# Rebalancing the late adaLN modulation tiles across the attention and output-projection steps, with reordered square sums and a later modulation matmul

A Trainium2 kernel in raw Bass, reviewed for correctness before it was run.

## The reference

~~~python
import jax, jax.numpy as jnp
from jax import lax
import numpy as np
D_MODEL = 1024
BATCH = 1
SEQ = 512
DEPTH = 1
D_MIX = D_MODEL
CONV_CH = D_MIX // 2
CONV_GROUPS = 8
CONV_K = 3
ATT_HEADS = 8
ATT_W = D_MIX - CONV_CH
HEAD_DIM = ATT_W // ATT_HEADS
Q_BLOCK = 128
PROJ_COLS = 3 * CONV_CH + 3 * ATT_W + ATT_HEADS
PEER_HEADS = 8
N_KEYS = 128
N_EXPERTS = N_KEYS * N_KEYS
PEER_TOPK = 16
D_KEY = 256
TOKEN_CHUNK = 128
EPS = 1e-6
kernel_name = "hymba_conv_fox_peer_adaln_block"
def rms_norm(x, g):
    xf = x.astype(jnp.float32)
    y = xf * lax.rsqrt(jnp.mean(xf * xf, axis=-1, keepdims=True) + EPS)
    return (y * g.astype(jnp.float32)).astype(x.dtype)
def modulate(h, shift, scale):
    return h * (1 + scale[:, None, :]) + shift[:, None, :]
def short_gated_conv(conv_b, conv_c, conv_h, conv_w):
    z = conv_c * conv_h
    kern = conv_w.reshape(CONV_K, 1, CONV_CH)
    zc = lax.conv_general_dilated(z, kern, window_strides=(1,), padding=[(CONV_K - 1, 0)],
                                  dimension_numbers=('NWC', 'WIO', 'NWC'),
                                  feature_group_count=CONV_CH)
    return conv_b * zc
def forgetting_attention(q, k, v, log_f):
    _, S_, _, hd = q.shape
    Ft = jnp.cumsum(log_f, axis=1).transpose(0, 2, 1)
    scale = hd ** -0.5
    outs = []
    for i in range(S_ // Q_BLOCK):
        st = i * Q_BLOCK
        en = st + Q_BLOCK
        logits = jnp.einsum('bqhd,bkhd->bhqk', q[:, st:en], k[:, :en]) * scale
        bias = Ft[:, :, st:en, None] - Ft[:, :, None, :en]
        mask = jnp.arange(en)[None, :] <= jnp.arange(st, en)[:, None]
        logits = jnp.where(mask, logits + bias, -jnp.inf)
        p = jax.nn.softmax(logits, axis=-1)
        outs.append(jnp.einsum('bhqk,bkhd->bqhd', p, v[:, :en]))
    return jnp.concatenate(outs, axis=1)
def peer_ffn(h, w_q, sk1, sk2, eu, ev):
    B_, S_, D = h.shape
    q = (h @ w_q).astype(jnp.float32).reshape(B_, S_, PEER_HEADS, 2, D_KEY // 2)
    s1 = jnp.einsum('bshd,nd->bshn', q[..., 0, :], sk1.astype(jnp.float32))
    s2 = jnp.einsum('bshd,nd->bshn', q[..., 1, :], sk2.astype(jnp.float32))
    v1, i1 = lax.top_k(s1, PEER_TOPK)
    v2, i2 = lax.top_k(s2, PEER_TOPK)
    cand_s = (v1[..., :, None] + v2[..., None, :]).reshape(B_, S_, PEER_HEADS, PEER_TOPK * PEER_TOPK)
    cand_i = (i1[..., :, None] * N_KEYS + i2[..., None, :]).reshape(B_, S_, PEER_HEADS, PEER_TOPK * PEER_TOPK)
    top_s, pos = lax.top_k(cand_s, PEER_TOPK)
    eidx = jnp.take_along_axis(cand_i, pos, axis=-1)
    g = jax.nn.softmax(top_s, axis=-1)
    n_chunks = (B_ * S_) // TOKEN_CHUNK
    hc = h.reshape(n_chunks, TOKEN_CHUNK, D)
    ic = eidx.reshape(n_chunks, TOKEN_CHUNK, PEER_HEADS * PEER_TOPK)
    gc = g.reshape(n_chunks, TOKEN_CHUNK, PEER_HEADS * PEER_TOPK)
    def chunk(args):
        ht, it, gt = args
        u = eu[it]
        a = jax.nn.gelu(jnp.einsum('ckd,cd->ck', u, ht).astype(jnp.float32), approximate=False) * gt
        return jnp.einsum('ck,ckd->cd', a.astype(ht.dtype), ev[it])
    out = lax.map(chunk, (hc, ic, gc))
    return out.reshape(B_, S_, D)
def setup_inputs(seed: int = 0) -> dict:
    key = jax.random.key(seed)
    ks = jax.random.split(key, 17)
    nrm = jax.random.normal
    f32 = jnp.float32
    return {
        "x": nrm(ks[0], (BATCH, SEQ, D_MODEL), f32),
        "c": nrm(ks[1], (BATCH, D_MODEL), f32),
        "w_ada": nrm(ks[2], (DEPTH, D_MODEL, 6 * D_MODEL), f32) * (0.5 * D_MODEL ** -0.5),
        "b_ada": 0.01 * nrm(ks[3], (DEPTH, 6 * D_MODEL), f32),
        "norm1_g": 1.0 + 0.02 * nrm(ks[4], (DEPTH, D_MODEL), f32),
        "w_in": nrm(ks[5], (DEPTH, D_MODEL, PROJ_COLS), f32) * D_MODEL ** -0.5,
        "b_fgate": jax.random.uniform(ks[6], (DEPTH, ATT_HEADS), f32, 1.0, 4.0),
        "conv_w": nrm(ks[7], (DEPTH, CONV_K, CONV_CH), f32) * CONV_K ** -0.5,
        "q_norm_g": 1.0 + 0.02 * nrm(ks[8], (DEPTH, HEAD_DIM), f32),
        "k_norm_g": 1.0 + 0.02 * nrm(ks[9], (DEPTH, HEAD_DIM), f32),
        "w_out": nrm(ks[10], (DEPTH, D_MIX, D_MODEL), f32) * D_MIX ** -0.5,
        "norm2_g": 1.0 + 0.02 * nrm(ks[11], (DEPTH, D_MODEL), f32),
        "w_peer_q": nrm(ks[12], (DEPTH, D_MODEL, PEER_HEADS * D_KEY), f32) * D_MODEL ** -0.5,
        "sub_keys_1": nrm(ks[13], (DEPTH, N_KEYS, D_KEY // 2), f32) * (D_KEY // 2) ** -0.5,
        "sub_keys_2": nrm(ks[14], (DEPTH, N_KEYS, D_KEY // 2), f32) * (D_KEY // 2) ** -0.5,
        "expert_u": nrm(ks[15], (DEPTH, N_EXPERTS, D_MODEL), f32) * D_MODEL ** -0.5,
        "expert_v": nrm(ks[16], (DEPTH, N_EXPERTS, D_MODEL), f32) * 0.5,
    }
def reference(x, c, w_ada, b_ada, norm1_g, w_in, b_fgate, conv_w, q_norm_g, k_norm_g,
              w_out, norm2_g, w_peer_q, sub_keys_1, sub_keys_2, expert_u, expert_v):
    B_, S_, _ = x.shape
    cuts = [CONV_CH, 2 * CONV_CH, 3 * CONV_CH, 3 * CONV_CH + ATT_W,
            3 * CONV_CH + 2 * ATT_W, 3 * CONV_CH + 3 * ATT_W]
    for l in range(DEPTH):
        mod = jax.nn.silu(c) @ w_ada[l] + b_ada[l]
        sh1, sc1, g1, sh2, sc2, g2 = jnp.split(mod, 6, axis=-1)
        h = modulate(rms_norm(x, norm1_g[l]), sh1, sc1)
        p = h @ w_in[l]
        cb, cc, ch, q, k, v, fg = jnp.split(p, cuts, axis=-1)
        y_conv = short_gated_conv(cb, cc, ch, conv_w[l])
        q = rms_norm(q.reshape(B_, S_, ATT_HEADS, HEAD_DIM), q_norm_g[l]).astype(jnp.float32)
        k = rms_norm(k.reshape(B_, S_, ATT_HEADS, HEAD_DIM), k_norm_g[l]).astype(jnp.float32)
        v = v.reshape(B_, S_, ATT_HEADS, HEAD_DIM).astype(jnp.float32)
        log_f = jax.nn.log_sigmoid((fg + b_fgate[l]).astype(jnp.float32))
        y_att = forgetting_attention(q, k, v, log_f).reshape(B_, S_, ATT_W).astype(x.dtype)
        y = jnp.concatenate([y_conv, y_att], axis=-1) @ w_out[l]
        x = x + g1[:, None, :] * y
        h2 = modulate(rms_norm(x, norm2_g[l]), sh2, sc2)
        y2 = peer_ffn(h2, w_peer_q[l], sub_keys_1[l], sub_keys_2[l], expert_u[l], expert_v[l])
        x = x + g2[:, None, :] * y2
    return x
_drawn_inputs = setup_inputs
def setup_inputs(seed=0):
    import zlib
    import numpy as np
    out = dict(_drawn_inputs(seed))
    spreads = {}
    factors = {'b_ada': 3.659,
     'norm1_g': 4.715,
     'q_norm_g': 64.0,
     'k_norm_g': 64.0,
     'norm2_g': 39.632,
     'b_fgate': 16.799}
    for name, (base, spread) in spreads.items():
        noise = np.random.default_rng([zlib.crc32(name.encode()), seed]).standard_normal(out[name].shape)
        drawn = base * np.exp(spread * noise) if base else spread * noise
        out[name] = __import__('jax').numpy.asarray(drawn.astype(out[name].dtype))
    for name, factor in factors.items():
        out[name] = (out[name] * factor).astype(out[name].dtype)
    return out
~~~

## The kernel before

This version passed the check below.

Parts that the change does not touch are left out, as marked.

~~~python
from contextlib import ExitStack
import concourse.bass as bass
from concourse import mybir
F32 = mybir.dt.float32
F32R = mybir.dt.float32r
BF16 = mybir.dt.bfloat16
U32 = mybir.dt.uint32
ALU = mybir.AluOpType
ACT = mybir.ActivationFunctionType
AX = mybir.AxisListType
P = 128
D = 1024
T = 512
DK = D // P
TT = T // P
HEADS = 8
HD = 64
CT = 4
TOPK = 16
NK = 128
PH = 8
EPS = 1e-6
LOWEST = -3.0e38
MASKED = -1.0e30
RING = 4
LINE = 1024
AREA = 107 * 1024 + 256
C_V, C_Q, C_CONV, C_OUT, C_PEER, C_U, C_E = 0, 4, 12, 24, 32, 48, 176
ADA = 48
LATE_PARTS = (2, 4, 5, 3)
HEAD_TILES = (0, 3, 3, 2, 3, 3, 2, 2)
OUT_TILES = (2, 2, 2, 2, 2, 2, 2, 0)
ADA_RING = 2
ADA_LATE = len(LATE_PARTS) * DK
QUARTERS = 4
QW = D // QUARTERS
ADA_SUMMED = 6
SQ_RING = 4
TOK_GROUP = 8
TOK_BLOCK = 32
GROUP = 4
HALF = T // 2
PAIR = TT // 2
ROWS = 8
SPLIT = D // 2
COEFS = 4
COEF_RING = 8
BEHIND = 5
AHEAD = 2
DENSE_ORDER = (4, 5, 6, 7, 0, 1, 2, 3)
TURNED_ORDER = (0, 1, 3, 2)
POOL_LO = 2
PAIRED = 2
U_A2, U_T, U_B, U_C = 31, 33, 36, 100
BODY_CHUNKS = 16
BODY_GROUPS = 8
GROUPS = HALF // TOK_GROUP
BLOCKS = HALF // TOK_BLOCK
TAKE_GROUPS = 8
SCORE_RING = 3
DECAY_RING = 4
SM_C, SM_BADA, SM_G1, SM_G2, SM_CW, SM_GQ, SM_GK, SM_BF = 0, 8, 56, 64, 72, 84, 85, 86
SM_N = SM_BF + 1
def build(nc, x_t, small, w_fg, sub_keys, w_ada, w_front, out_t):
    gelu_dram = nc.dram_tensor("gelu_spill", (PAIR, P, NK // RING, RING * P), F32).ap()
    decay_dram = nc.dram_tensor("decay_rows", (HEADS, T), F32).ap()
    gate_dram = nc.dram_tensor("gate_spill", (NK // GROUP, P, BLOCKS, GROUP * TOK_BLOCK), F32).ap()
    with ExitStack() as ctx:
        def sb(name, shape, dt):
            return ctx.enter_context(nc.sbuf_tensor(name, shape, dt))
        def sem(name):
            return ctx.enter_context(nc.semaphore(name))
        mod = sb("mod", [P, ADA], F32)
        stat = sb("stat", [P, 2, 4, TT], F32)
        gs = sb("gs", [P, 2, DK], F32)
        ident = sb("ident", [P, P], F32)
        ones = sb("ones", [P, P], F32)
        head_ones = sb("head_ones", [P, P], F32)
        keys = sb("keys", [P, 2, NK], F32)
        iota_key = sb("iota_key", [P, NK], F32)
        identb = sb("identb", [P, P], BF16)
        maskb = sb("maskb", [P, P], BF16)
        raw = sb("raw", [P, RING, D], F32)
        whi = sb("whi", [P, RING, D], F32R)
        wlo = sb("wlo", [P, RING, D], F32R)
        xt = sb("xt", [P, DK, T], F32)
        ahi = sb("ahi", [P, DK, T], F32R)
        alo = sb("alo", [P, DK, T], F32R)
        area = nc.sbuf_base
        assert area % LINE == 0, area
        sb("area_tiles", [P, AREA // 4], F32)
        sm = sb("sm", [P, SM_N], F32)
        silu = sb("silu", [P, 3, DK], F32)
        gqs = sb("gqs", [P, 1], F32)
        eps = sb("eps", [P, 1], F32)
        root_scratch = sb("root_scratch", [P, 1], F32)
        iota_slot = sb("iota_slot", [P, TOPK], F32)
        def at(name, kib, shape, dt):
            n = 4 if dt != BF16 else 2
            for d in shape[1:]:
                n *= d
            assert area + kib * 1024 + n <= area + AREA, (name, area, kib, n)
            return nc.alloc_sbuf_tensor_at(name, shape, dt, offset=int(area + kib * 1024))
        ada1 = at("ada1", 0, [P, 2 * DK, D], F32)
        adasum1 = at("adasum1", 66, [P, QUARTERS, 2 * QW], F32)
        wfg = at("wfg", 60, [P, D], F32)
        wfg_hi = at("wfg_hi", 0, [P, D], F32R)
        wfg_lo = at("wfg_lo", 4, [P, D], F32R)
        fz = at("fz", 56, [HEADS, 6, T], F32)
        qsq_hi = at("qsq_hi", 8, [P, 2, T], F32R)
        qsq_lo = at("qsq_lo", 12, [P, 2, T], F32R)
        head_ones_r = at("head_ones_r", 16, [P, P], F32R)
        yhi = at("yhi", 0, [P, DK, T], F32R)
        ylo = at("ylo", 16, [P, DK, T], F32R)
        q_of = [at(f"q_of{h}", (32, 34, 36, 38, 81.25, 101.25, 103.25, 105.25)[h], [P, T], F32) for h in range(HEADS)]
        kn = at("kn", 40, [P, CT, T], F32)
        vt = at("vt", 48, [P, TT, T], F32)
        probs = [[at(f"probs{b}_{q}", 56 + 5 * b + q * (q + 1) / 4, [P, (q + 1) * P], F32) for q in range(TT)]
                 for b in range(2)]
        probs_t = [at(f"probs_t{k}", 66 + (0, 2, 3.5, 4.5)[k], [P, T - k * P], F32) for k in range(TT)]
        decay = at("decay", 71, [P, DECAY_RING, T], F32)
        zbuf = at("zbuf", 79, [P, T + 2], F32)
        neg_f = at("neg_f", 68, [HEADS, T], F32)
        sq = at("sq", 85.25, [P, 2, T], F32)
        sq4 = at("sq4", 85.25, [P, SQ_RING, T], F32)
        std = at("std", 91.25, [P, 2, T], F32)
        rstd = at("rstd", 95.25, [P, T], F32)
        hraw = at("hraw", 97.25, [P, 2, T], F32)
        hfull = at("hfull", 101.25, [P, 2, T], F32)
        sq2 = at("sq2", 56, [P, 2, T], F32)
        sqsum = at("sqsum", 60, [P, T], F32)
        diag = at("diag", 62, [P, TT, P], F32)
# ... lines 133 to 182 left out
        ps = ctx.enter_context(nc.psum_tensor("ps", [P, 8, 512], F32))
# ... lines 184 to 196 left out
        BANK = D // 2
# ... lines 198 to 308 left out
        QK_BANKS = (0, 1, 2, 7)
# ... lines 310 to 317 left out
        def head_tiles(h):
            return range(sum(HEAD_TILES[:h]), sum(HEAD_TILES[:h + 1]))
        def out_tiles(j):
            first = sum(HEAD_TILES) + sum(OUT_TILES[:j])
            return range(first, first + OUT_TILES[j])
        def lo_parts(n, k):
            return (alo_first_ready, alo_ready)[n], k + 1
# ... lines 325 to 766 left out
        def _(dve):
# ... lines 768 to 776 left out
            v.tensor_tensor(silu[:, 0, :], sm[:, SM_C:SM_C + DK], silu[:, 2, :], ALU.mult).then_inc(silu_ready, 1)
            def add_square(k):
                dve.wait_ge(sq_ready, DK + k + 1)
                if k == 0:
# ... lines 781 to 812 left out
            def ada_term(total, k, tile, ready, so_far):
                if k == 0:
                    v.tensor_scalar(total, tile, silu[:, 0, 0:1], None, ALU.mult).then_inc(ready, 1)
                else:
                    v.scalar_tensor_tensor(total, tile, silu[:, 0, k:k + 1], so_far, ALU.mult, ALU.add).then_inc(ready, 1)
            def take_mod(n, done, bank=7):
                first = LATE_PARTS[n] * DK
                dve.wait_ge(adasum_done, done)
                v.tensor_tensor(mod[:, first:first + DK], ps[:, bank, first:first + DK],
                                sm[:, SM_BADA + first:SM_BADA + first + DK], ALU.add).then_inc(mod_ready, 1)
            def pair_squares(i):
# ... lines 824 to 876 left out
            dve.drain()
            v.tensor_tensor_scan(neg_f[:, :], fz[:, 1, :], fz[:, 0, :], 0.0, ALU.mult, ALU.add)\
             .then_inc(neg_f_ready, 1)
            def head_squares_lo(i):
                if i >= 2:
                    dve.wait_ge(qss_ready, i - 1)
                dve.wait_ge(qsq_hi_ready, i + 1)
                v.tensor_tensor(qsq_lo[:, i % 2, :], sq[:, i % 2, :], qsq_hi[:, i % 2, :].bitcast(F32), ALU.subtract)\
                 .then_inc(qsq_lo_ready, 1)
            def head_normed(i):
                dve.drain()
                dve.wait_ge(qstd_ready, i + 1)
                v.reciprocal(rstd[:, :], std[:, i % 2, :])
                dve.drain()
                if i >= CT:
                    v.scalar_tensor_tensor(kn[:, i % CT, :], ps[:, QK_BANKS[i % 4], :], sm[:, SM_GK:SM_GK + 1], rstd[:, :],
                                           ALU.mult, ALU.mult).then_inc(qk_ready, 1)
                    return
                for b in range(2):
                    own = slice(b * HD, (b + 1) * HD)
                    last = v.scalar_tensor_tensor(q_of[2 * i + b][own, :], ps[own, QK_BANKS[i % 4], :], gqs[own, :],
                                                  rstd[own, :], ALU.mult, ALU.mult)
                last.then_inc(qk_ready, 1)
            for i in range(2 * CT):
                head_squares_lo(i)
                if i >= 1:
                    head_normed(i - 1)
            head_normed(2 * CT - 1)
            def conv_part(n):
                i = n // 3
                if n % 3 == 1:
                    dve.wait_ge(cgate_ready, i + 1)
                    dve.wait_ge(chunk_used, C_CONV + n + 1)
                    v.tensor_tensor(zbuf[:, 2:T + 2], ps[:, conv_bank(n), :], cgate[:, :], ALU.mult).then_inc(z_ready, 1)
                    dve.drain()
                    w = [sm[:, SM_CW + 3 * i + k:SM_CW + 3 * i + k + 1] for k in range(3)]
                    v.tensor_scalar(taps[:, :], zbuf[:, 0:T], w[0], None, ALU.mult)
                    for k in (1, 2):
                        dve.drain()
                        v.scalar_tensor_tensor(taps[:, :], zbuf[:, k:T + k], w[k], taps[:, :], ALU.mult, ALU.add)
                    dve.drain()
                elif n % 3 == 2:
                    dve.wait_ge(chunk_used, C_CONV + n + 1)
                    v.tensor_tensor(yconv[:, :], ps[:, conv_bank(n), :], taps[:, :], ALU.mult).then_inc(yconv_ready, 1)
            def conv_lo(n):
                i = n // 3
                if n % 3 == 2:
                    dve.wait_ge(yconv_hi, i + 1)
                    v.tensor_tensor(ylo[:, i, :], yconv[:, :], yhi[:, i, :].bitcast(F32), ALU.subtract)\
                     .then_inc(yconv_lo, 1)
            def ada_late(tiles):
                for a in tiles:
                    if a % DK == 0 and DK <= a < 3 * DK:
                        dve.wait_ge(adasum_done, a // DK)
                    dve.wait_ge(ada2_in[a % ADA_RING], 16 * (a // ADA_RING + 1))
                    dve.drain()
                    total = adasum2[:, :] if a < 3 * DK else ada_late_so_far
                    ada_term(adasum3[:, :] if a == ADA_LATE - 1 else total, a % DK, ada2[:, a % ADA_RING, :], ada2_used, total)
            def heads_lo(pair):
                k = CT + pair
                dve.wait_ge(att_hi, pair + 1)
                v.tensor_tensor(ylo[:, k, :], ps[:, 6, :], yhi[:, k, :].bitcast(F32), ALU.subtract)\
                 .then_inc(att_lo, 1)
            for h in range(HEADS + 1):
                b = h % 2
                if h < HEADS:
                    dve.wait_ge(decay_in[h % DECAY_RING], 16 * (h // DECAY_RING + 1))
                    if h >= 2:
                        dve.wait_ge(pt_done, 4 * (h - 1))
                    for q in range(TT):
                        n = (q + 1) * P
                        dve.wait_ge(logits_done, 4 * h + q + 1)
                        v.tensor_tensor_reduce(out=probs[b][q][:, :], in0=ps[:, 2 + q % 2, 0:n], in1=decay[:, h % DECAY_RING, 0:n],
                                               scale=1.0, scalar=LOWEST, op0=ALU.add, op1=ALU.max,
                                               accum_out=stat[:, b, 0, q:q + 1]).then_inc(logits_taken, 1)
                    dve.drain()
                    v.tensor_scalar(stat[:, b, 1, :], stat[:, b, 0, :], -1.0, None, ALU.mult).then_inc(max_ready, 1)
                if h >= 3 and h % 2 == 1:
                    heads_lo(h // 2 - 1)
                for n in chunks_to_take(h):
                    conv_part(n)
                if h < HEADS:
                    dve.wait_ge(exp_ready, 4 * h + 4)
                    v.reciprocal(stat[:, b, 3, :], stat[:, b, 2, :])
                    dve.drain()
                    for q in range(TT):
                        last = v.tensor_scalar(probs[b][q][:, :], probs[b][q][:, :], stat[:, b, 3, q:q + 1], None,
                                               ALU.mult)
                    last.then_inc(probs_ready, 1)
                for n in chunks_to_take(h):
                    conv_lo(n)
                if h < HEADS:
                    ada_late(head_tiles(h))
            heads_lo(CT - 1)
            for n in range(2):
                take_mod(n, 2)
            dve.drain()
            v.scalar_tensor_tensor(gs[:, 1, :], mod[:, 4 * DK:5 * DK], 1.0, sm[:, SM_G2:SM_G2 + DK],
                                   ALU.add, ALU.mult)
            for j in range(DK):
                dve.wait_ge(chunk_used, C_OUT + j + 1)
                v.scalar_tensor_tensor(xt[:, j, :], ps[:, j % 2, :], sh(2, j), xt[:, j, :], ALU.mult, ALU.add)\
                 .then_inc(x_updated, 1)
                if j >= 1:
                    add_square(j - 1)
                ada_late(out_tiles(j))
            take_mod(3, 3)
            token_reciprocals()
            modulated(1, 3, 0, DK)
            take_mod(2, 4, bank=6)
            def rank_scores(c):
                dve.wait_ge(scores_taken, c + 1)
                tiles = [scores[:, c % SCORE_RING, t * NK:(t + 1) * NK] for t in range(TT)]
                rest = [scores_b[:, t * NK:(t + 1) * NK] for t in range(TT)]
                for t in range(TT):
                    v.max(top_v[:, t, c, 0:8], tiles[t])
                dve.drain()
                for t in range(TT):
                    v.match_replace(rest[t], top_v[:, t, c, 0:8], tiles[t], LOWEST)
                for t in range(TT):
                    v.max_index(top_i[:, t, c, 0:8], top_v[:, t, c, 0:8], tiles[t])
                dve.drain()
                for t in range(TT):
                    v.max(top_v[:, t, c, 8:16], rest[t])
                dve.drain()
                for t in range(TT):
                    last = v.max_index(top_i[:, t, c, 8:16], top_v[:, t, c, 8:16], rest[t])
                last.then_inc(scores_ranked, 1)
            for c in range(2 * PH):
                rank_scores(c)
            dve.drain()
            v.memset(esum[:, :, :], 0.0)
            v.tensor_copy(slot_of[:, :, :], iota_slot[:, :].unsqueeze(2).to_broadcast([P, TOPK, PH * TOPK]))
            def pick_experts(t, last=False):
                values = top_v[:, t, :, :].rearrange("p (h s) a -> p h s a", s=2)
                v.tensor_copy(second_v, values[:, :, 1, :])
                dve.drain()
                v.tensor_tensor(cand[:, :, :].rearrange("p h (a b) -> p h a b", b=TOPK),
                                values[:, :, 0, :].unsqueeze(3).to_broadcast([P, PH, TOPK, TOPK]),
                                second_v.unsqueeze(2).to_broadcast([P, PH, TOPK, TOPK]), ALU.add)
                for k in range(2):
                    v.tensor_copy(index_of[:, k, :, :],
                                  top_i[:, t, :, :].rearrange("p (h k) a -> p k a h", k=2)[:, k, :, :])
                dve.drain()
                for h in range(PH):
                    v.max(best[:, h, 0:8], cand[:, h, :])
                dve.drain()
                for h in range(PH):
                    v.max_index(pos[:, h * TOPK:h * TOPK + 8], best[:, h, 0:8], cand[:, h, :])
                    v.match_replace(cand_b[:, h, :], best[:, h, 0:8], cand[:, h, :], LOWEST)
                dve.drain()
                for h in range(PH):
                    v.max(best[:, h, 8:16], cand_b[:, h, :])
                dve.drain()
                for h in range(PH):
                    v.max_index(pos[:, h * TOPK + 8:(h + 1) * TOPK], best[:, h, 8:16], cand_b[:, h, :])
                v.tensor_tensor(picked[:, 2, t * P:(t + 1) * P].rearrange("p (h a) -> p h a", a=TOPK), best[:, :, :],
                                best[:, :, 0:1].to_broadcast([P, PH, TOPK]), ALU.subtract)
                dve.drain()
                v.tensor_scalar(pos_ab[:, 0, :], pos[:, :], 4, None, ALU.logical_shift_right)
                v.tensor_scalar(pos_ab[:, 1, :], pos[:, :], TOPK - 1, None, ALU.bitwise_and)
                dve.drain()
                for k in range(2):
                    v.tensor_copy(pos_of[:, k, :].rearrange("p (s h) -> p s h", h=PH),
                                  pos_ab[:, k, :].rearrange("p (h s) -> p s h", h=PH))
                dve.drain()
                wide = [P, 2, TOPK, PH * TOPK]
                v.tensor_tensor(hit[:, :, :, :], pos_of[:, :, :].unsqueeze(2).to_broadcast(wide),
                                slot_of[:, :, :].unsqueeze(1).to_broadcast(wide), ALU.is_equal)
                dve.drain()
                by_slot = hit[:, :, :, :].rearrange("p k a (s h) -> p (k a) s h", h=PH)
                v.tensor_tensor(by_slot, by_slot,
                                index_of.rearrange("p k a h -> p (k a) h").unsqueeze(2)
                                .to_broadcast([P, 2 * TOPK, TOPK, PH]), ALU.mult)
                dve.drain()
                for k in range(2):
                    ins = v.tensor_reduce(picked[:, k, t * P:(t + 1) * P].rearrange("p (h s) -> p s h", h=PH),
                                          hit[:, k, :, :].rearrange("p a (s h) -> p s h a", h=PH), AX.X, ALU.add)
                if last:
                    ins.then_inc(topk_done, 1)
                dve.drain()
            def weights_normed(pair):
                dve.wait_ge(gate_exp, pair + 1)
                grouped = picked[:, 2, pair * HALF:(pair + 1) * HALF].rearrange("p (g a) -> p g a", a=TOPK)
                sums, roots = (esum[:, m, pair * PAIR * PH:(pair + 1) * PAIR * PH] for m in range(2))
                v.tensor_reduce(sums, grouped, AX.X, ALU.add)
                dve.drain()
                v.reciprocal(roots, sums)
                dve.drain()
                return v.tensor_tensor(grouped, grouped, roots.unsqueeze(2).to_broadcast([P, PAIR * PH, TOPK]), ALU.mult)
            pick_experts(0)
            pick_experts(1, last=True)
            weights_normed(0).then_inc(gates_ready, 1)
            dve.wait_ge(slots_done, 1)
            for k in range(2):
                v.tensor_copy(slots[:, k, :], ps[:, k, 0:HALF]).then_inc(slots_taken, 1)
            dve.wait_ge(gate_hi_ready, 1)
            v.tensor_tensor(gate_lo[:, :], ps[:, 2, 0:HALF], gate_hi[:, :].bitcast(F32), ALU.subtract)\
             .then_inc(slots_taken, 1)
            dve.drain()
            taken = TAKE_GROUPS * TOK_GROUP
            def take_tokens(i):
                dve.drain()
                for k in range(2):
                    v.tensor_copy(tok[:, k, :], slots[:, k, bass.ts(i, taken)])
# ... lines 1082 to 1192 left out
            def add_out(j, f):
                bank = ps[:, 4 + j // 2, :] if f == 1 else dense_turned(j // 2)
                total = bank[:, j % 2 * HALF:(j % 2 + 1) * HALF]
                x_j = xt[:, j, f * HALF:(f + 1) * HALF]
                v.scalar_tensor_tensor(x_j, total, sh(5, j), x_j, ALU.mult, ALU.add).then_inc(out_ready, 1)
# ... lines 1198 to 1209 left out
        def _(pe):
# ... lines 1211 to 1226 left out
            def project_as_ready(chunks, outs, hi, lo, waits):
                for n, (k, hi_wait, lo_wait) in enumerate(waits):
# ... lines 1229 to 1241 left out
                    if n == 0:
                        pe.wait_ge(*lo_wait)
                        for c, out in zip(chunks, outs):
                            lo_product(c, out)
            def modulation(total, first, bank=7):
                for k in range(total.shape[-1] // P):
                    n = first + k
                    last = mm(ps[:, bank, n:n + 1], total[:, column(k)], ones[:, 0:1], start=True, stop=True)
                return last
            def late_modulation(n, total=adasum2, bank=7):
                pe.wait_ge(ada2_used, (n + 1) * DK)
                modulation(total, LATE_PARTS[n] * DK, bank).then_inc(adasum_done, 1)
            def first_modulation(q):
                columns = [(part, m) for part in range(2) for m in range(2)]
# ... lines 1256 to 1293 left out
                value_products(second, ahi, whi)
                if c < C_Q - 1:
                    first_modulation(c - C_V + 1)
                value_products(second, ahi, wlo)
                pe.wait_ge(*lo_parts(0, first))
                value_products(first, alo, whi)
                pe.wait_ge(*lo_parts(0, second))
                value_products(second, alo, whi, final=second == DK - 1).then_inc(chunk_used, 1)
            pe.wait_ge(wfg_lo_ready, 1)
            product(ps[:, 5, :], [((wfg_hi[:, column(k)], wfg_lo[:, column(k)]), (ahi[:, k, :], alo[:, k, :]))
                                  for k in range(DK)]).then_inc(fg_done, 1)
            def head_squares(i):
                pe.wait_ge(qsq_lo_ready, i + 1)
                out = ps[:, 3 + i % 2, :]
                mm(out, head_ones_r[:, :], qsq_hi[:, i % 2, :], start=True, stop=False)
                mm(out, head_ones_r[:, :], qsq_lo[:, i % 2, :], start=False, stop=True).then_inc(qss_ready, 1)
            for i in range(2 * CT):
                if i < 3:
                    pe.wait_ge(v_taken, i + 1)
                elif i >= 4:
                    pe.wait_ge(qk_ready, i - 3)
                project(C_Q + i, ps[:, QK_BANKS[i % 4], :], ahi, alo)
                if i == 1:
                    pe.wait_ge(v_taken, TT)
                    pe.wait_ge(head_ones_ready, 1)
                if i >= 1:
                    head_squares(i - 1)
            def logits(h, q):
                n = (q + 1) * P
                if 4 * h + q >= 2:
                    pe.wait_ge(logits_taken, 4 * h + q - 1)
                mm(ps[:, 2 + q % 2, 0:n], q_of[h][:, column(q)], kn[:, h // 2, 0:n], start=True, stop=False)
                mm(ps[:, 2 + q % 2, column(q)], identb[:, :], maskb[:, :], start=False, stop=True)\
                    .then_inc(logits_done, 1)
            def probs_transposed(h, k):
                pe.wait_ge(probs_ready, h + 1)
                if 4 * h + k >= 2:
                    pe.wait_ge(pt_taken, 4 * h + k - 1)
                for q in range(k, TT):
                    last = nc.tensor.transpose(ps[:, 4 + k % 2, column(q)], probs[h % 2][q][:, column(k)], ident[:, :])
                last.then_inc(pt_done, 1)
            def weighted_values(h):
                half = slice(h % 2 * HD, (h % 2 + 1) * HD)
                if h % 2 == 0 and h >= 2:
                    pe.wait_ge(att_lo, h // 2)
                pe.wait_ge(pt_taken, 4 * h + 4)
                for k in range(TT):
                    last = mm(ps[half, 6, k * P:T], vt[:, k, h * HD:(h + 1) * HD], probs_t[k][:, :],
                              start=k == 0, stop=k == TT - 1)
                last.then_inc(pv_done, 1)
            def conv_chunk(n):
                if n >= before + 2:
                    pe.wait_ge(*conv_taken(n - 2))
                project(C_CONV + n, ps[:, conv_bank(n), :], ahi, alo)
            pe.wait_ge(neg_f_ready, 1)
            conv_chunk(0)
            head_squares(2 * CT - 1)
            pe.wait_ge(qk_ready, 2 * CT - 1)
            conv_chunk(1)
            pe.wait_ge(zeros_ready, HEADS)
            pe.wait_ge(qk_ready, 2 * CT)
            for h in range(HEADS + 1):
                for pair in range(2):
                    if h < HEADS:
                        logits(h, 2 * pair)
                        logits(h, 2 * pair + 1)
                    if h == 1 and pair == 0:
                        for n in range(before):
                            pe.wait_ge(*conv_taken(n))
                    if h >= 1:
                        probs_transposed(h - 1, 2 * pair)
                        probs_transposed(h - 1, 2 * pair + 1)
                if h in (4, 7):
                    late_modulation((h - 4) // 3)
                if h < HEADS:
                    conv_chunk(step_chunks(h)[0])
                if h >= 1:
                    weighted_values(h - 1)
                if h < HEADS:
                    for n in step_chunks(h)[1:]:
                        conv_chunk(n)
            project_as_ready([C_OUT], [ps[:, 0, :]], yhi, ylo,
                             [(CT + k, (att_hi, k + 1), (att_lo, k + 1)) for k in range(CT - 1)]
                             + [(k, (yconv_hi, k + 1), (yconv_lo, k + 1)) for k in range(CT)]
                             + [(DK - 1, (att_hi, CT), (att_lo, CT))])
            for j in range(1, DK):
                if j >= 2:
                    pe.wait_ge(x_updated, j - 1)
                project(C_OUT + j, ps[:, j % 2, :], yhi, ylo)
            def token_sums(tile, first=False, final=False):
                for t in range(TT):
                    last = mm(norm_sums[:, t:t + 1], tile[:, column(t)], ones[:, 0:1], start=first and t == 0, stop=final,
                              skip_group_check=True)
                return last
            pe.wait_ge(mod_ready, QUARTERS + 2)
            late_modulation(3, total=adasum3)
            pe.wait_ge(sq_added, DK - 1)
            token_sums(sqsum, first=True)
            pe.wait_ge(sq_ready, 2 * DK)
            token_sums(sq2[:, (DK - 1) % 2, :], final=True).then_inc(ss_ready, 1)
            late_modulation(2, bank=6)
            for t in range(TT):
                pe.wait_ge(diag_ready, t + 1)
                last = mm(rstds[1][:, column(t)], ones[:, :], diag[:, t, :], start=True, stop=True)
            last.then_inc(rstd_ready, 1)
            def key_scores(c):
                pe.wait_ge(pq_taken, c + 1)
                if c >= 2:
                    pe.wait_ge(scores_taken, c - 1)
                for t in range(TT):
                    last = mm(ps[:, 2 + c % 2, column(t)], pq[:, c % 2, column(t)], keys[:, c % 2, :],
                              start=True, stop=True)
                last.then_inc(scores_done, 1)
            pe.wait_ge(keys_in, 16)
            project_as_ready([C_PEER, C_PEER + 1], [ps[:, 0, :], ps[:, 1, :]], ahi, alo,
                             [(k, (ahi_ready, DK + k + 1), lo_parts(1, k)) for k in range(DK)])
            key_scores(0)
            for c in range(2, 2 * PH):
                pe.wait_ge(pq_taken, c - 1)
                project(C_PEER + c, ps[:, c % 2, :], ahi, alo)
                key_scores(c - 1)
            key_scores(2 * PH - 1)
            pe.wait_ge(mod_ready, QUARTERS + 4)
            def u_slab(e, s):
                pe.wait_ge(lo_ready, e + (C_U + 1))
                wh, wl = (w[:, s % RING, :].rearrange("p (c k n) -> p c k n", c=RING, k=2) for w in (whi, wlo))
                for t in range(PAIR):
                    out = ps[:, 6 + t, :].rearrange("p (c n) -> p c n", c=RING)
                    if s % RING == 0:
                        pe.wait_ge(gelu_done, e + 1 + t)
                    for n in range(2):
                        k = s % RING * 2 + n
                        tokens = column(PAIR + t)
                        mm(out, ahi[:, k, tokens], wh[:, :, n, :], start=k == 0, stop=False)
                        mm(out, ahi[:, k, tokens], wl[:, :, n, :], start=False, stop=False)
                        last = mm(out, alo[:, k, tokens], wh[:, :, n, :], start=False, stop=k == DK - 1)
                    if t == 0 and s % RING == RING - 1:
                        last.then_inc(u_first_done, 1)
                last.then_inc(chunk_used, 1)
            def scatter(g, s):
                pe.wait_ge(onehot_ready, g + 1)
                for k in range(TOK_GROUP):
                    o = onehot[:, s % 2, k, :]
                    if k % 4 == 0:
                        pe.wait_ge(scat_added, g * 2 + (k // 4 + 1))
                    last = mm(ps[:, k // 2, k % 2 * 2 * NK:(k % 2 + 1) * 2 * NK], o[:, 0:NK], o[:, NK:3 * NK],
                              start=True, stop=True)
                    if k % 4 == 3:
                        last.then_inc(scat_done, 1)
            with pe.Fori(0, U_A2 // RING) as i:
                for s in range(RING):
                    u_slab(i * RING + s, s)
            for e in range(U_A2 // RING * RING, U_B):
                u_slab(e, e)
                if e == U_T:
                    pe.wait_ge(gates_ready, 1)
                    for k in range(3):
                        for t in range(PAIR):
                            last = nc.tensor.transpose(ps[:, k, column(t)], picked[:, k, column(t)], ident[:, :])
                    last.then_inc(slots_done, 1)
            pe.wait_ge(slots_taken, 3)
            with pe.Fori(0, (U_C - U_B) // BODY_CHUNKS) as i:
                for m in range(BODY_CHUNKS):
                    u_slab(i * BODY_CHUNKS + (U_B + m), m)
                    for j in groups_after(m):
                        scatter(i * BODY_GROUPS + j, j)
            with pe.Fori(U_C // RING, NK // RING) as i:
                for s in range(RING):
                    u_slab(i * RING + s, s)
            def v_tile(e, s, final=False):
                pe.wait_ge(prod_ready, e + 1)
                pe.wait_ge(values_ready, e + 1)
                slot = s % PAIRED
                vh, vl = value_hi[:, slot, :], value_lo[:, slot, :]
                for t in range(PAIR):
                    last = mm(dense_sums(t, 1), prod[:, slot, column(t)], value[:, slot, :],
                              start=False, stop=final, skip_group_check=True)
                if final:
                    last.then_inc(dense_done, 1)
                pe.wait_ge(plo_ready, e + 1)
                pe.wait_ge(value_lo_ready, e + 1)
                for t in range(PAIR):
                    out = dense_sums(t, 0)
                    mm(out, phi[:, slot, column(t)], vh, start=False, stop=False, skip_group_check=True)
                    mm(out, phi[:, slot, column(t)], vl, start=False, stop=False, skip_group_check=True)
                    last = mm(out, plo[:, slot, column(t)], vh, start=False, stop=final, skip_group_check=True)
                last.then_inc(dense_done if final else values_used, 1)
            def again(e, s):
                if not isinstance(e, int) or e > 0:
                    pe.wait_ge(gelu_done, e + (NK + 2))
                else:
                    pe.wait_ge(gelu_done, NK + 1)
                if not isinstance(e, int) or e >= POOL_LO:
                    pe.wait_ge(u_lo_ready, e - (POOL_LO - 1))
                else:
                    pe.wait_ge(lo_ready, e + (C_E + 1))
                product(u_again, [(weights(s % PAIRED, k), (ahi[:, k, 0:HALF], alo[:, k, 0:HALF])) for k in range(DK)])\
                    .then_inc(chunk_used, 1)
            pe.wait_ge(zero_ready, 1)
            pe.wait_ge(scat_added, 2 + 2 * GROUPS)
            for b in range(DK // 2):
                mm(ps[:, b, 0:1], ident[:, :], zero[:, :], start=True, stop=True)
            for e in range(PAIRED):
                again(e, e)
            for e in range(NK - PAIRED):
                v_tile(e, e)
# ... lines 1500 to 1522 left out
def kernel(x, c, w_ada, b_ada, norm1_g, w_in, b_fgate, conv_w, q_norm_g, k_norm_g,
# ... lines 1524 to 1541 left out
    small = np.concatenate([
        features(c[0]), features(b_ada[0]), features(norm1_g[0]), features(norm2_g[0]),
        conv_w[0].reshape(3, CT, P).transpose(2, 1, 0).reshape(P, 3 * CT),
        np.tile(q_norm_g[0], P // HD)[:, None], np.tile(k_norm_g[0], P // HD)[:, None],
# ... lines 1546 to 1556 left out
    aps = [nc.dram_tensor(n, a.shape, F32, kind="ExternalInput").ap() for n, a in arrays.items()]
    out_t = nc.dram_tensor("out_t", (D, T), F32, kind="ExternalOutput").ap()
# ... lines 1559 to 1562 left out
~~~

## The change

The change moves two of the 32 late adaLN weight tiles out of the output projection and into the attention heads, so the Vector engine has less left to do just before the second norm. It adds each finished square before waiting for the next output chunk, which fills the time spent waiting on the TensorE projection. It also puts the part-5 modulation matmuls (`late_modulation(2, bank=6)`) behind the rstd broadcast, so the critical normalisation no longer queues behind them.

~~~diff
--- before.py
+++ after.py
@@ -27,10 +27,10 @@
 AREA = 107 * 1024 + 256
 C_V, C_Q, C_CONV, C_OUT, C_PEER, C_U, C_E = 0, 4, 12, 24, 32, 48, 176
 ADA = 48
 LATE_PARTS = (2, 4, 5, 3)
-HEAD_TILES = (0, 3, 3, 2, 3, 3, 2, 2)
-OUT_TILES = (2, 2, 2, 2, 2, 2, 2, 0)
+HEAD_TILES = (0, 3, 3, 3, 3, 3, 3, 2)
+OUT_TILES = (2, 2, 2, 2, 2, 2, 0, 0)
 ADA_RING = 2
 ADA_LATE = len(LATE_PARTS) * DK
 QUARTERS = 4
 QW = D // QUARTERS
@@ -973,13 +973,13 @@
             dve.drain()
             v.scalar_tensor_tensor(gs[:, 1, :], mod[:, 4 * DK:5 * DK], 1.0, sm[:, SM_G2:SM_G2 + DK],
                                    ALU.add, ALU.mult)
             for j in range(DK):
+                if j >= 1:
+                    add_square(j - 1)
                 dve.wait_ge(chunk_used, C_OUT + j + 1)
                 v.scalar_tensor_tensor(xt[:, j, :], ps[:, j % 2, :], sh(2, j), xt[:, j, :], ALU.mult, ALU.add)\
                  .then_inc(x_updated, 1)
-                if j >= 1:
-                    add_square(j - 1)
                 ada_late(out_tiles(j))
             take_mod(3, 3)
             token_reciprocals()
             modulated(1, 3, 0, DK)
@@ -1390,13 +1390,13 @@
             pe.wait_ge(sq_added, DK - 1)
             token_sums(sqsum, first=True)
             pe.wait_ge(sq_ready, 2 * DK)
             token_sums(sq2[:, (DK - 1) % 2, :], final=True).then_inc(ss_ready, 1)
-            late_modulation(2, bank=6)
             for t in range(TT):
                 pe.wait_ge(diag_ready, t + 1)
                 last = mm(rstds[1][:, column(t)], ones[:, :], diag[:, t, :], start=True, stop=True)
             last.then_inc(rstd_ready, 1)
+            late_modulation(2, bank=6)
             def key_scores(c):
                 pe.wait_ge(pq_taken, c + 1)
                 if c >= 2:
                     pe.wait_ge(scores_taken, c - 1)
~~~

## The check

The check is the build for the chip, then a run in the instruction-level simulator with its race detector on. The run must end, and the outputs must be finite and agree with the reference within bounds. The ways it can end:

A. it passes
B. a data race: two accesses to the same memory (SBUF, PSUM or DRAM) that nothing orders, a PSUM bank conflict among them
C. a semaphore race: a wait that different increments can meet, or an increment or clear that is not ordered with a wait and can change what the wait sees
D. deadlock or hang: instructions wait on each other for ever, whether the build finds the cycle, the simulator stops, or the run times out
E. NaN or inf turns up in an output or on the way
F. wrong values: finite, but they differ from the reference by more than the check allows
G. a read of memory that was never written or still holds another tile's data, or an access out of bounds
H. the build refuses the kernel: no space, an operand or instruction that the hardware rules do not allow, or a check of the builder such as low-precision accumulation
I. the chip stops the program with an error

## The review, before the run

**Tile totals.** `HEAD_TILES` sums to 20 and `OUT_TILES` to 12. That is 32 = `ADA_LATE`, so every tile is still consumed once and in order. `ada2_in` and `ada2_used` end at the same counts.

**Placement of tiles against `adasum_done` (highest risk).** `ada_late` holds the first tile of a new part until TensorE has consumed the old sum: `if a % DK == 0 and DK <= a < 3 * DK: dve.wait_ge(adasum_done, a // DK)`. Tile 8 needs `adasum_done >= 1` and tile 16 needs 2. In the code shown only `late_modulation` increments this semaphore. The `take_mod` counts (2, 2, 3, 4) fit four increments in all. TensorE issues the first two at fixed steps: `if h in (4, 7): late_modulation((h - 4) // 3)`.

- Before: head tiles were h1: 0–2, h2: 3–5, h3: 6–7, h4: 8–10, h5: 11–13, h6: 14–15, h7: 16–17. Tile 8 fell at the end of Vector step 4 and tile 16 at the end of step 7. By then the Vector engine had taken all logits of that same step, so TensorE could reach the modulation.
- After: h3: 6–8, h4: 9–11, h5: 12–14, h6: 15–17, h7: 18–19. Tile 8 now falls at the end of Vector step 3, and tile 16 at the end of step 6. Each is one step earlier than the TensorE step that releases it.

**Can TensorE reach `late_modulation(0)` while Vector is stopped in step 3?**
- After heads 0–3, `logits_taken` is 16.
- TensorE step 4: `logits(4, 0)` waits for 15 and `logits(4, 1)` for 16. Both pass.
- `probs_transposed(3, 0)` and `(3, 1)` need `probs_ready >= 4`, which Vector posted before its step-3 `ada_late`. They pass.
- `logits(4, 2)` executes `pe.wait_ge(logits_taken, 4 * h + q - 1)`, which is 17.
- The 17th increment is Vector's `tensor_tensor_reduce` for h=4, q=0. In Vector's program order that comes after `ada_late(head_tiles(3))`.
- `late_modulation(0)` comes after both pairs of step 4, so it is behind that wait.

Vector therefore waits for `adasum_done >= 1`, and TensorE waits for `logits_taken >= 17`. Each increment sits behind the other engine's wait. The logits banks alternate over two (`2 + q % 2`), so TensorE can run only two logits ahead, not four.

Tile 16 would repeat the cycle. Vector in step 6 would want `adasum_done >= 2`, while `logits(7, 2)` wants `logits_taken >= 29` and only 28 exist.

The `ada2_used` side is fine: `late_modulation(0)` wants 8, and tiles 0–7 are done. Lack of data is not what blocks it.

**`add_square(j - 1)` before the chunk wait.** It needs the square of x tile j-1, whose update was issued in the previous trip. TensorE's `x_updated >= j - 1` does not depend on this trip. The order stays acyclic and the `sq_added` counts are unchanged. Safe.

**`late_modulation(2, bank=6)` after the rstd matmuls.** `adasum2` keeps tiles 16–23, because tiles from 24 on accumulate into `ada_late_so_far`. `take_mod(2, 4, bank=6)` still waits for the fourth increment. On Vector it follows `token_reciprocals()` and `modulated(...)`, neither of which should need that increment. Safe as far as the shown code goes.

**Races, shapes, numerics.** No operand, address, bank or dtype changes. The `adasum2` reuse guard is intact; it is the guard that blocks. The accumulation order per part is the same, so values would match if the run ended.

Least trust: the third tile in `HEAD_TILES[3]`, measured against `if h in (4, 7)`.

A 2%, B 1%, C 1%, D 94%, E 0.5%, F 0.5%, G 0.5%, H 0.5%, I 0%.

Forecast: D.

## The result

The version deadlocked.

~~~text
DeadlockException: Deadlock detected!
simulate(): machine quiescent with 18 timeline(s) still parked — deadlock:
  core 0 I-10577: parked on DeviceAcquire { device: Engine { engine: PE, component: WAIT_STAGE }, role: OTHER, parts: DeviceParts { mask: 65535, mode: 0 } }
  core 0 I-10577: parked on SemWait { wait: SyncWait { sync_type: semaphore, id: 173, ant_name: Some("logits_taken"), wait_mode: sem_ge_imm, wait_value: Some(17), wait_reg: None }, receive_overhead_ns: 29 }
  core 0 I-10578: parked on DeviceAcquire { device: Engine { engine: PE, component: WAIT_STAGE }, role: OTHER, parts: DeviceParts { mask: 65535, mode: 0 } }
  core 0 I-10580: parked on DeviceAcquire { device: Engine { engine: PE, component: WAIT_STAGE }, role: OTHER, parts: DeviceParts { mask: 65535, mode: 0 } }
  core 0 I-10581: parked on DeviceAcquire { device: Engine { engine: PE, component: WAIT_STAGE }, role: OTHER, parts: DeviceParts { mask: 65535, mode: 0 } }
  core 0 I-10583: parked on DeviceAcquire { device: Engine { engine: PE, component: WAIT_STAGE }, role: OTHER, parts: DeviceParts { mask: 65535, mode: 0 } }
  core 0 I-1571: parked on SemWait { wait: SyncWait { sync_type: semaphore, id: 104, ant_name: Some("hi_ready"), wait_mode: sem_ge_reg, wait_value: None, wait_reg: Some("Pool_tmp_1568") }, receive_overhead_ns: 35 }
  core 0 I-1572: parked on DeviceAcquire { device: Engine { engine: Pool, component: WAIT_STAGE }, role: OTHER, parts: DeviceParts { mask: 65535, mode: 0 } }
  core 0 I-265: parked on SemWait { wait: SyncWait { sync_type: semaphore, id: 135, ant_name: Some("ada2_used"), wait_mode: sem_ge_imm, wait_value: Some(9), wait_reg: None }, receive_overhead_ns: 0 }
  core 0 I-3641: parked on SemWait { wait: SyncWait { sync_type: semaphore, id: 177, ant_name: Some("pt_done"), wait_mode: sem_ge_imm, wait_value: Some(15), wait_reg: None }, receive_overhead_ns: 4 }
  core 0 I-6521: parked on SemWait { wait: SyncWait { sync_type: semaphore, id: 136, ant_name: Some("adasum_done"), wait_mode: sem_ge_imm, wait_value: Some(1), wait_reg: None }, receive_overhead_ns: 11 }
  Core 0: PE waits for DVE, DVE waits for PE.
  The program has branches, so an instruction said to be still to come may never run.
  Core 0: PE is stuck at I-10577 (Matmult, kernel.py:1325): logits_taken (Sem173) is 16 and must be >= 17. DVE I-17313 (ISA, kernel.py:949) would add 1, but comes 5 instructions after I-6521, where DVE is stuck; 15 more instructions would add to it.
[cut]
~~~

## The repair

A later version passed the same check. Against the failing version:

~~~diff
--- before.py
+++ after.py
@@ -22,20 +22,20 @@
 EPS = 1e-6
 LOWEST = -3.0e38
 MASKED = -1.0e30
 RING = 4
 LINE = 1024
 AREA = 107 * 1024 + 256
 C_V, C_Q, C_CONV, C_OUT, C_PEER, C_U, C_E = 0, 4, 12, 24, 32, 48, 176
 ADA = 48
 LATE_PARTS = (2, 4, 5, 3)
-HEAD_TILES = (0, 3, 3, 3, 3, 3, 3, 2)
-OUT_TILES = (2, 2, 2, 2, 2, 2, 0, 0)
+HEAD_TILES = (0, 3, 3, 2, 3, 3, 2, 3)
+OUT_TILES = (2, 2, 2, 2, 2, 2, 1, 0)
 ADA_RING = 2
 ADA_LATE = len(LATE_PARTS) * DK
 QUARTERS = 4
 QW = D // QUARTERS
 ADA_SUMMED = 6
 SQ_RING = 4
 TOK_GROUP = 8
 TOK_BLOCK = 32
 GROUP = 4
~~~

## Why

**The fault.** The new `HEAD_TILES = (0, 3, 3, 3, 3, 3, 3, 2)` puts a guarded tile one head step ahead of the TensorE step that releases it.

Counting up the tuple, step 3 gets tiles 6, 7 and 8. Tile 8 opens a new part, so `ada_late` stops on `dve.wait_ge(adasum_done, a // DK)`, which asks for 1. That wait is right in itself, because tile 8 restarts the sum in `adasum2`. The increment comes from `late_modulation(0)`, which TensorE issues under `if h in (4, 7):`, in its step 4.

**Code order on Vector.**
- Step 3 takes head 3's four logits, normalises and posts `probs_ready`, then calls `ada_late(head_tiles(3))`. The wait for tile 8 is there.
- The first `tensor_tensor_reduce` of step 4 comes after it. That instruction makes the 17th increment of `logits_taken`.

**Code order on TensorE, step 4.**
- `logits(4, 0)` waits for 15 and `logits(4, 1)` for 16. Four heads of four logits have given exactly 16, so both pass.
- `probs_transposed(3, 0)` and `probs_transposed(3, 1)` follow.
- `logits(4, 2)` then executes `pe.wait_ge(logits_taken, 4 * h + q - 1)` with 17.
- `late_modulation(0)` stands after both pairs, so it is behind this wait.

Vector waits for `adasum_done` 1, which TensorE holds behind `logits(4, 2)`. TensorE waits for `logits_taken` 17, which Vector holds behind tile 8. Neither can move.

**The tool's message fits.**
- I-10577 on TensorE waits for 17 with the semaphore at 16, and I-6521 on Vector waits for `adasum_done` 1.
- The tool says 15 more instructions would add to `logits_taken` after I-17313. Heads 4 to 7 hold 16 such reductions, so I-17313 is the first of head 4.
- A parked wait for `pt_done` 15 also agrees. Three full heads give 12 and the two transposes above give 14. The 15th is `probs_transposed(3, 2)`, behind the stuck logits.
- A parked wait for `ada2_used` 9 agrees with tile 8 never being consumed.

**A second cycle of the same kind.** In the failing tuple, step 6 gets tiles 15, 16 and 17. Tile 16 wants `adasum_done` 2, released in TensorE's step 7. There `logits(7, 2)` wants `logits_taken` 29, with 28 posted. The run stopped before reaching this, so it is read from the code and not run.

**The repair.** `(0, 3, 3, 2, 3, 3, 2, 3)` gives step 3 tiles 6–7, step 4 tiles 8–10, step 6 tiles 14–15 and step 7 tiles 16–18. Tile 8 is back in step 4 and tile 16 in step 7, as in the version before.

Vector reaches each guard only after all four reductions of that same step. TensorE's last logits wait in the step asks for `4 * h + 2`, and `4 * h + 4` are then posted. `late_modulation` also finds its 8 or 16 in `ada2_used`, since tiles 0–7 and 0–15 precede those steps. The cycle is gone, so this is a cure and not a silenced check.

The two entries lowered to 2, `HEAD_TILES[3]` and `HEAD_TILES[6]`, do the work. By the counting above, lowering only the first would leave tile 16 in step 6 (not run). The third tile in step 7 and `OUT_TILES[6] = 1` only bring the total back to 32. Tile 18 meets no guard, since 18 is not a multiple of 8.

The earlier `add_square(j - 1)` and the later `late_modulation(2, bank=6)` are untouched in the version that passed, so they did not cause the hang.

**Not settled.** The report is cut, and the code of several parked instructions, such as the Pool one on `hi_ready`, is left out. Whether they wait on this cycle or simply on later work is not shown.

## On a chip

A chip would hang as well: each engine runs its own stream in program order here and the two waits can never be met. The page "Debugging Trainium Hangs" of the Trainium skill lists an unsatisfiable set of semaphore waits as a cause of kernel-level hangs, and such a run would be expected to end in an execution timeout. This rests on that page and the code; no chip run is shown.

## The review in hindsight

The review was right in letter and in cause. The deciding step was to turn both tuples into tile ranges per step and set them beside `if h in (4, 7)`: "Each is one step earlier than the TensorE step that releases it."

That alone would not prove a deadlock, since TensorE might have run ahead into step 4. The review closed this by walking TensorE's step 4 wait by wait. It found "`logits(4, 2)` executes `pe.wait_ge(logits_taken, 4 * h + q - 1)`, which is 17", with only 16 posted. The tool reported exactly that pair of waits.

Its second prediction, for tile 16, was never reached by the run. The repair nevertheless moves that tile back too. Its judgement that the `add_square` and `late_modulation(2, bank=6)` moves were safe is borne out by the passing version, which keeps both.

## What to carry to other kernels

When work is moved between steps of one engine's schedule, recount which item lands in which step and find every item that carries a wait on another engine. For each, place the increment in the other engine's program order and list the waits in front of it. If one of those needs something the first engine posts only after its own wait, the two deadlock. A total that still adds up, here 32 tiles, says nothing about this. How far the other engine can run ahead is limited by its own waits, here the one that guards two logits banks, so count it out.
